# A change to a kernel

A Trainium2 kernel in raw Bass. Each change is traced through the code before it is run; then its result is given, and at the end why.

## The inputs

From the reference program:

~~~python
D_MODEL = 1024
BATCH = 1
SEQ = 512
DEPTH = 2
N_MIXERS = 2
N_GDN_LAYERS = (DEPTH + N_MIXERS - 1) // N_MIXERS
N_MLA_LAYERS = DEPTH // N_MIXERS
GDN_HEADS = 8
GDN_HEAD_DIM = 128
GDN_KEY_DIM = GDN_HEADS * GDN_HEAD_DIM
GDN_VALUE_DIM = GDN_HEADS * GDN_HEAD_DIM
GDN_CONV = 4
GDN_CHUNK = 64
GDN_IN = 2 * GDN_KEY_DIM + 2 * GDN_VALUE_DIM + 2 * GDN_HEADS
MLA_HEADS = 8
MLA_NOPE = 128
MLA_ROPE = 64
MLA_V = 128
MLA_Q_RANK = 384
MLA_KV_RANK = 256
MLA_IN = MLA_Q_RANK + MLA_KV_RANK + MLA_ROPE
ROPE_THETA = 10000.0
Q_BLOCK = 128
D_FF = ((8 * D_MODEL + 3 * 256 - 1) // (3 * 256)) * 256
N_MOD = 6
EPS = 1e-6
DEPTH_2 = 1
RET_HEADS = 4
RET_QK_DIM = 128
RET_V_DIM = 256
RET_CHUNK = 128
ATTN_Q_HEADS = 16
ATTN_KV_HEADS = 2
ATTN_HEAD_DIM = 64
WINDOW = 128
ATTN_BLOCK = 128
D_FF_2 = -(-8 * D_MODEL // (3 * 256)) * 256
RET_QK = RET_HEADS * RET_QK_DIM
RET_V = RET_HEADS * RET_V_DIM
ATTN_Q = ATTN_Q_HEADS * ATTN_HEAD_DIM
ATTN_KV = ATTN_KV_HEADS * ATTN_HEAD_DIM
def setup_inputs(seed=0):
    out = dict(first_inputs(seed))
    for name, value in second_inputs(seed + 1).items():
        if name != "x":
            out[name + "_2"] = value
    return out
def setup_inputs(seed=0):
    import zlib
    import numpy as np
    out = dict(_drawn_inputs(seed))
    spreads = {}
    factors = {'gdn_norm_g': 3.941,
     'mla_q_norm_g': 8.0,
     'mla_kv_norm_g': 7.739,
     'ln1_g_2': 3.765,
     'b_in_2': 2.796,
     'ret_norm_g_2': 8.0,
     'attn_sinks_2': 64.0,
     'ln2_g_2': 12.15,
     'lnf_g_2': 7.718}
    for name, (base, spread) in spreads.items():
        noise = np.random.default_rng([zlib.crc32(name.encode()), seed]).standard_normal(out[name].shape)
        drawn = base * np.exp(spread * noise) if base else spread * noise
        out[name] = __import__('jax').numpy.asarray(drawn.astype(out[name].dtype))
    for name, factor in factors.items():
        out[name] = (out[name] * factor).astype(out[name].dtype)
    return out
~~~

## The kernel

This version passes the check below. Parts that the changes do not touch are left out, as marked.

~~~python
import numpy as np
import concourse.bass as bass
from concourse import mybir
from contextlib import ExitStack
P = 128
DM, T, NT = 1024, 512, 4
KC = DM // P
SLAB = 2048
EPS = 1e-6
DFF = 2816
FA, FB = 16, 6
GH = 8
N_AB, N_GDN, N_OUT = 1, 16, 4
# ... lines 14 to 19 left out
G_GOUT = G_GDN + N_GDN
G_FFN0 = G_GOUT + N_OUT
# ... lines 22 to 27 left out
G_KV = G_GR + N_GR
G_AQ = G_KV + N_KV
G_GA = G_AQ + N_AQ
G_ROUT = G_GA + N_GA
# ... lines 32 to 39 stand in the diff
    V[name] = at[0]
    at[0] += n
for _n, _k in (("c", 8), ("ada_b", 96), ("mix_g", 16), ("ffn_g", 16), ("conv", 96), ("gdn_g", 1), ("a_log", 1),
               ("dt_b", 1), ("q_g", 3), ("kv_g", 2), ("fin_g", 8), ("ln1", 8), ("b_in", 42), ("ret_g", 8),
               ("ln2", 8), ("lnf", 8), ("sink", 16), ("zero", 1), ("kdec", 4), ("freq", 2), ("eps", 1), ("cdec", 4)):
    _vec(_n, _k)
NV = sum((8, 96, 16, 16, 96, 1, 1, 1, 3, 2, 8, 8, 42, 8, 8, 8, 16, 1, 4, 2, 1, 4))
C_ID, C_ONE, C_NEG, C_CAUS = 0, 128, 256, 384
NC_ = 512
class Chain:
    def __init__(self, eng, sem):
        self.eng, self.sem, self.base, self.at, self.i, self.per = eng, sem, 0, 0, None, 0
    def enter(self, i, per):
        self.i, self.per, self.at = i, per, 0
    def leave(self, n):
        assert self.at == self.per, (self.at, self.per)
        self.base, self.at, self.i = self.base + n * self.per, 0, None
    def link(self, ins):
        ins.then_inc(self.sem, 1)
        if self.i is None:
            self.base += 1
            self.eng.wait_ge(self.sem, self.base)
        else:
            self.at += 1
            self.eng.wait_ge(self.sem, self.i * self.per + (self.base + self.at))
class Slab:
    def __init__(self, b, i=None, step=0):
        self.b, self.i, self.step, self.slot = b, i, step, b % 2
    def plus(self, k):
        return self.b + k if self.i is None else self.i * self.step + (self.b + k)
    def prior(self, k=0, times=1):
        n = ((self.b - self.slot) // 2 + k) * times
        return n if self.i is None else self.i * (self.step // 2 * times) + n
    def next(self, k=1):
        return Slab(self.b + k, self.i, self.step)
def at(base, i=None, step=0):
    return base if i is None else i * step + base
def loop(eng, n, body, chain=None, per=0):
    with eng.Fori(0, n) as i:
        if chain:
            chain.enter(i, per)
        body(i)
    if chain:
        chain.leave(n)
def build(nc, slabs, ada, vecs, consts, masks, rope, vbias, pos, xin, out):
    fp32, f32r, i32 = mybir.dt.float32, mybir.dt.float32r, mybir.dt.int32
    ALU, ACT, AX = mybir.AluOpType, mybir.ActivationFunctionType, mybir.AxisListType
    V_, S_, T_ = nc.vector, nc.scalar, nc.tensor
    ctx = ExitStack()
    with ctx:
        def sb(name, shape, dt=fp32, scope=ctx):
            return scope.enter_context(nc.sbuf_tensor(name, shape, dt))
        def sem(name):
            return ctx.enter_context(nc.semaphore(name))
# ... lines 94 to 97 left out
        vec = sb("vec", [P, NV])
        cst = sb("cst", [P, NC_])
        ident, ones, neg, caus = (cst[:, c:c + P] for c in (C_ID, C_ONE, C_NEG, C_CAUS))
        mod = sb("mod", [P, 96])
        eps = vec[:, V["eps"]:V["eps"] + 1]
        gsc = sb("gsc", [P, 4 * KC])
        hH = sb("hH", [P, KC, T], f32r)
        hL = sb("hL", [P, KC, T], f32r)
        small = sb("small", [P, 64])
        posi = sb("posi", [P, T], i32)
        swp = sb("swp", [P, 2 * P])
        D = [ctx.enter_context(nc.psum_tensor(f"D{i}", [P, 2, T], fp32)) for i in range(4)]
        first = ExitStack()
        ctx.enter_context(first)
        adar = [sb(f"adar{s}", [P, SLAB], scope=first) for s in range(2)]
        cact = sb("cact", [P, KC], scope=first)
        gdn = ExitStack()
        lvl = sb("lvl", [P, 7 * P], i32, gdn)
# ... lines 116 to 121 left out
        sq = sb("sq", [P, 4, T], scope=gdn)
# ... lines 123 to 125 left out
        kb = sb("kb", [P, 2, T], scope=gdn)
# ... lines 127 to 133 left out
        go = sb("go", [P, KC, T], scope=gdn)
# ... lines 135 to 140 left out
        nrs = sb("nrs", [P, T], scope=ffn)
# ... lines 142 to 157 left out
        ntm = sb("ntm", [P, 2, T], scope=mla)
# ... lines 159 to 164 left out
        rcos, rsin, acos, asin, intra, qdec, win = (tab[:, k * T:k * T + T] for k in range(7))
# ... lines 166 to 169 left out
        kq = sb("kq", [P, 2, T], scope=blk2)
# ... lines 171 to 177 left out
        rsq = sb("rsq", [P, 2, T], scope=blk2)
        mg = sb("mg", [P, KC, T], scope=blk2)
        blk2.close()
        x_in, slab_in, ada_in = sem("x_in"), [sem("slab_in0"), sem("slab_in1")], [sem("ada_in0"), sem("ada_in1")]
# ... lines 182 to 188 stand in the diff
        aH_ready, aL_ready = sem("aH_ready"), sem("aL_ready")
        out_done = sem("out_done")
        tab_in = sem("tab_in")
        rms_ready, x_added = sem("rms_ready"), sem("x_added")
        fsq_ready, fold_ready, fss_ready = sem("fsq_ready"), sem("fold_ready"), sem("fss_ready")
        def product(pe, s, kc, nt, H, L, between={}):
            pe.wait_ge(lo_ready, s.plus(1))
            if s.b >= 2:
                pe.wait_ge(bank_free[s.slot], s.prior())
# ... lines 198 to 207 left out
        def product_first(pe, s, kc, nt, H, L, ready):
            pe.wait_ge(lo_ready, s.plus(1))
            if s.b >= 2:
                pe.wait_ge(bank_free[s.slot], s.prior())
# ... lines 212 to 220 left out
        def h_batch(pe, hb):
            return lambda k: pe.wait_ge(h_ready, KC * hb + k + 1)
        def product_t(pe, s, kc, H, L, width=2 * P, between={}):
            pe.wait_ge(lo_ready, s.plus(1))
            pe.wait_ge(bank_free[s.slot], s.prior())
# ... lines 226 to 236 left out
        def split_hi(act, s, n=SLAB):
            act.wait_ge(slab_in[s.slot], s.prior(1, 16))
            if s.b >= 2:
                act.wait_ge(slab_done, s.plus(-1))
            S_.activation(hi[s.slot][:, 0:n], raw[s.slot][:, 0:n], ACT.Copy).then_inc(hi_ready, 1)
        def split_lo(dve, s, n=SLAB):
# ... lines 243 to 271 stand in the diff
            if s.b >= 2:
                sp.wait_ge(lo_ready, s.plus(-1))
            sp.dma_start(raw[s.slot][:], slabs[bass.ds(s.plus(0), 1), :, :].rearrange("a p n -> p (a n)")
                         if s.i is not None else slabs[s.b, :, :]).then_inc(slab_in[s.slot], 16)
# ... lines 276 to 283 stand in the diff
                pe.wait_ge(sq_ready, KC * PLAIN.index(n) + c + 1)
                last = T_.matmul(D[2][:, 0, :], ones, nsq[:, c % 2, :], start=(c == 0), stop=(c == KC - 1))
                last.then_inc(sq_used, 1)
        def x_normed(n):
            return lambda eng: eng.wait_ge(xg_ready, KC * n)
        def x_written(eng, g):
            for s in (Slab(g - 1), Slab(g - 2)):
                eng.wait_ge(bank_free[s.slot], s.prior(1))
# ... lines 292 to 295 left out
        def norm_act(act, n, nrs, ntm, shift, to_h=True, then=None):
            if then is not None:
                split_hi(act, Slab(then))
            S_.preload_act_table_set("natural_log_exp_and_others")
            if n in PLAIN:
                act.wait_ge(sq_used, KC * PLAIN.index(n) + KC)
            else:
                act.wait_ge(fss_ready, FINAL.index(n) + 1)
            S_.activation(nrs, D[2][:, 0, :], ACT.Ln, bias=eps).then_inc(rms_ready, 1)
            act.wait_ge(rms_ready, 2 * n + 1)
            S_.activation(nrs, nrs, ACT.Exp, scale=-0.5).then_inc(rms_ready, 1)
            for c in range(KC if to_h else 0):
                act.wait_ge(xg_ready, KC * n + c + 1)
                S_.activation(hH[:, c, :], ntm[:, c % 2, :], ACT.Identity, bias=shift(c)).then_inc(hh_ready, 1)
        def norm_dve(dve, n, hb, nrs, ntm, gain, shift, then=None):
            if then is not None:
                split_lo(dve, Slab(then))
            dve.wait_ge(rms_ready, 2 * n + 2)
            for c in range(KC + 1):
                if c < KC:
                    if c >= 2:
                        dve.wait_ge(h_ready, KC * hb + c - 1)
                    V_.scalar_tensor_tensor(out=ntm[:, c % 2, :], in0=x[:, c, :], scalar=gain(c), in1=nrs,
                                            op0=ALU.mult, op1=ALU.mult).then_inc(xg_ready, 1)
                if c >= 1:
                    dve.wait_ge(hh_ready, KC * hb + c)
                    dve.wait_ge(xg_ready, KC * n + c)
                    V_.scalar_tensor_tensor(out=hL[:, c - 1, :], in0=ntm[:, (c - 1) % 2, :], scalar=shift(c - 1),
                                            in1=hH[:, c - 1, :], op0=ALU.add, op1=ALU.subtract).then_inc(h_ready, 1)
        def norm_x_dve(dve, n, nrs, gain):
            dve.wait_ge(rms_ready, 2 * n + 2)
            for c in range(KC):
                V_.scalar_tensor_tensor(out=x[:, c, :], in0=x[:, c, :], scalar=gain(c), in1=nrs,
                                        op0=ALU.mult, op1=ALU.mult).then_inc(xg_ready, 1)
        def to_h_act(act, src):
            for c in range(KC):
                S_.activation(hH[:, c, :], src[:, c, :], ACT.Copy).then_inc(hh_ready, 1)
        def to_h_dve(dve, hb, src):
            for c in range(KC):
                dve.wait_ge(hh_ready, KC * hb + c + 1)
                V_.tensor_tensor(hL[:, c, :], src[:, c, :], hH[:, c, :], ALU.subtract).then_inc(h_ready, 1)
# ... lines 337 to 345 left out
        def add_dve(dve, base, n, nt, gate):
            def body(i):
                for j in range(2):
                    s = Slab(base + j, i, 2)
                    dve.wait_ge(slab_done, s.plus(1))
# ... lines 351 to 394 left out
        MD = lambda layer, part: 48 * layer + KC * part
        def gain_cols(chain, norm, src, layer, part):
            chain.link(V_.scalar_tensor_tensor(
                out=gsc[:, KC * norm:KC * norm + KC], in0=mod[:, MD(layer, part):MD(layer, part) + KC], scalar=1.0,
                in1=vec[:, V[src] + KC * layer:V[src] + KC * layer + KC], op0=ALU.add, op1=ALU.mult))
        def mod_dve(dve, chain, lo_, hi_, ada_n):
            dve.wait_ge(ada_done, ada_n)
            V_.tensor_tensor(mod[:, lo_:hi_], D[3][:, 1, lo_:hi_], vec[:, V["ada_b"] + lo_:V["ada_b"] + hi_],
                             ALU.add).then_inc(mod_ready, 1)
# ... lines 404 to 408 left out
        def tiles(t_, m=None):
# ... lines 410 to 470 left out
        def gdn_act(act):
            def body(p):
# ... lines 473 to 495 left out
                S_.activation(sq[:, 2:4], ks[:], ACT.Square).then_inc(gg["sq"], 1)
# ... lines 497 to 499 left out
                S_.activation(sq[:], sq[:], ACT.Exp, scale=-0.5).then_inc(gg["rt"], 1)
                conv_done(2)
                s = Slab(G_GDN + 3, p, PAIR)
                act.wait_ge(slab_done, s.plus(1))
                S_.activation(gs[:], D[s.slot][:], ACT.Silu).then_inc(bank_free[s.slot], 1)
                for lv in range(7):
                    for m in range(2 if lv else 0):
                        w("pp", 2 * lv - 1 + m, 12)
                        S_.activation(sq[:, m], D[0][:, m, :], ACT.Copy).then_inc(gg["pb"], 1)
# ... lines 509 to 512 left out
                S_.activation(sq[:, 2:4], D[0][:], ACT.Copy).then_inc(gg["wt"], 1)
# ... lines 514 to 517 left out
                S_.activation(sq[:, 0:2], D[2][:], ACT.Square, scale=P ** -0.5).then_inc(gg["osq"], 1)
                w("oss", 1, 1)
                S_.activation(sq[:, 2:4], D[0][:], ACT.Ln, bias=eps).then_inc(gg["ort"], 1)
                w("ort", 1, 2)
                S_.activation(sq[:, 2:4], sq[:, 2:4], ACT.Exp, scale=-0.5).then_inc(gg["ort"], 1)
            loop(act, GH // 2, body)
        def gdn_dve(dve, chain):
            def body(p):
                L = chain.link
                w = lambda n, k, per: dve.wait_ge(gg[n], at(k, p, per))
                def conv(j):
                    s = Slab(G_GDN + j, p, PAIR)
                    dve.wait_ge(slab_done, s.plus(1))
# ... lines 531 to 569 left out
                V_.tensor_tensor(kb[:], ks[:], kb[:], ALU.mult).then_inc(gg["kbq"], 1)
                V_.tensor_tensor(qd[:], qs[:], eg[:], ALU.mult).then_inc(gg["kbq"], 1)
                w("expd", 1, 1)
                for m in range(2):
                    w("gram", m + 1, 3)
                    V_.scalar_tensor_tensor(out=up[:, m], in0=D[1][:, m, :], scalar=-1.0, in1=dt[:, m], op0=ALU.mult,
                                            op1=ALU.mult).then_inc(gg["up"], 1)
# ... lines 577 to 583 stand in the diff
                V_.tensor_tensor(att[:], D[2][:], dt[:], ALU.mult).then_inc(gg["up"], 1)
                w("kt", 1, 2)
                for m in range(2):
                    h1 = bass.ds(at(m, p, 2), 1)
                    V_.tensor_tensor(tiles(kb, m), tiles(D[0], m), tsc[:, 3, :, h1].to_broadcast([P, NT, P]), ALU.mult)
# ... lines 589 to 592 left out
                for m in range(2):
                    h1 = bass.ds(at(m, p, 2), 1)
                    last = V_.tensor_tensor(tiles(vs, m), tiles(D[1], m),
                                            tsc[:, 1, :, h1].to_broadcast([P, NT, P]), ALU.mult)
# ... lines 597 to 603 stand in the diff
                for t in range(NT - 1):
                    w("stp", t + 1, NT - 1)
                    for m in range(2):
                        if t == 0:
# ... lines 608 to 617 left out
                V_.tensor_tensor(go[:, bass.ds(at(0, p, 2), 2), :], sq[:, 2:4], gs[:], ALU.mult).then_inc(gg["of"], 1)
            loop(dve, GH // 2, body, chain, 3 * 3 + 4)
        def gdn_pe(pe):
            def body(p):
                w = lambda n, k, per: pe.wait_ge(gg[n], at(k, p, per))
                blk = lambda t_, b: t_[:, b // NT, (b % NT) * P:(b % NT) * P + P]
                heads = [range(m * NT, m * NT + NT) for m in range(2)]
# ... lines 625 to 631 left out
                def squares(a):
                    w("sq", a + 1, 2)
                    if a:
                        w("rt", 1, 3)
                    else:
                        w("dif", 1, 1)
                    for m in range(2):
# ... lines 639 to 645 stand in the diff
                along(att)
                product(pe, slab(1), KC, 2, hH, hL, {8: gc_rows})
                ada_at(0)
                product(pe, slab(2), KC, 2, hH, hL, {8: lambda: squares(0)})
                ada_at(1)
                product(pe, slab(3), KC, 2, hH, hL, {4: lambda: squares(1)})
                ada_at(2)
                pe.wait_ge(bank_free[slab(2).slot], slab(2).prior(1))
# ... lines 654 to 662 left out
                pe.wait_ge(bank_free[slab(3).slot], slab(3).prior(1))
# ... lines 664 to 736 left out
        def linear_pe(pe, base, n, kc, nt, H, L, ready, ada_base=None):
            per = 2 if ada_base is None else 4
            def body(i):
                for j in range(per):
                    s = Slab(base + j + (per if i is not None else 0), i, per)
                    if i is None and j == 0:
                        product_first(pe, s, kc, nt, H, L, ready)
# ... lines 744 to 750 stand in the diff
            hidden = lambda off: lambda k: pe.wait_ge(aL_ready, 11 * f + off + k // 2 + 1) if k % 2 == 0 else None
            linear_pe(pe, base, N_GUA, KC, 2, hH, hL, h_batch(pe, hb), ada_base)
            linear_pe(pe, base + N_GUA, N_DNA, FA, 1, aH, aL, hidden(0))
            base += N_GUA + N_DNA
            linear_pe(pe, base, N_GUB, KC, 2, hH, hL, h_batch(pe, hb))
            final_pe(pe, base + N_GUB, FB, aH, aL, hidden(FA // 2), n)
        def ffn_act(act, base, f, nf):
            for ng, nd in ((N_GUA, N_DNA), (N_GUB, N_DNB)):
                def body(i):
                    s = Slab(base, i, 2)
                    act.wait_ge(slab_done, s.plus(1))
# ... lines 762 to 764 left out
                    act.wait_ge(bank_free[u.slot], u.prior(1))
                    S_.activation(aH[:, bass.ds(at(0, i, 2), 2), :], af[:], ACT.Copy).then_inc(aH_ready, 1)
# ... lines 767 to 773 left out
        def ffn_dve(dve, base, f, gate):
            for part, (ng, nd) in enumerate(((N_GUA, N_DNA), (N_GUB, N_DNB))):
                def body(i):
# ... lines 777 to 779 left out
                    dve.wait_ge(slab_done, u.plus(1))
                    dve.wait_ge(bank_free[s.slot], s.prior(1))
                    V_.tensor_tensor(af[:], sg[:], D[u.slot][:], ALU.mult).then_inc(bank_free[u.slot], 1)
                    dve.wait_ge(aH_ready, at(11 * f + part * FA // 2 + 1, i, 1))
                    two = bass.ds(at(0, i, 2), 2)
                    V_.tensor_tensor(aL[:, two, :], af[:], aH[:, two, :], ALU.subtract).then_inc(aL_ready, 1)
# ... lines 786 to 792 left out
        ms = {n: sem("m_" + n) for n in ("ang", "trig", "sq", "ss", "rs", "cn", "cH", "cL", "ksw", "kr", "sw", "qr", "sc",
# ... lines 794 to 814 left out
        def mla_in_pe(pe):
# ... lines 816 to 818 left out
            for c in range(5):
                pe.wait_ge(ms["sq"], c + 1)
# ... lines 821 to 825 left out
        def mla_in_act(act):
            for j in range(N_MIN):
                s = Slab(G_MIN + j)
                act.wait_ge(slab_done, s.plus(1))
# ... lines 830 to 958 left out
        def mla_dve(dve, chain, hb):
            def body(p):
# ... lines 961 to 980 left out
                        V_.tensor_scalar(mxs[:, u:u + 1], mxs[:, u:u + 1], -MS, None, ALU.mult).then_inc(ms["mx"], 1)
# ... lines 982 to 991 left out
                two = bass.ds(at(0, p, 2), 2)
# ... lines 993 to 998 left out
        pairs = lambda ap: ap.unsqueeze(1).to_broadcast([P, 2, T])
# ... lines 1000 to 1079 left out
        def ret_dve(dve, chain):
            def body(i):
                L = chain.link
                for m in range(2):
# ... lines 1084 to 1129 left out
                    two = bass.ds(at(2 * m, i, 4), 2)
                    V_.tensor_tensor(rL[:, two, :], ry[:], rH[:, two, :], ALU.subtract).then_inc(rs_["L"], 1)
# ... lines 1132 to 1138 left out
        def merge_act(act, base, bias0):
            def body(i):
                s = Slab(base, i, 2)
                u = s.next()
                act.wait_ge(slab_done, s.plus(1))
# ... lines 1144 to 1147 left out
                act.wait_ge(bank_free[u.slot], u.prior(1))
                split_hi(act, u.next(2))
            loop(act, N_OUT, body)
        def merge_dve(dve, chain, base, add):
            def body(i):
# ... lines 1153 to 1155 left out
                dve.wait_ge(slab_done, u.plus(1))
                dve.wait_ge(bank_free[s.slot], s.prior(1))
                two = mg[:, bass.ds(at(0, i, 2), 2), :]
                if add:
                    chain.link(V_.tensor_tensor(tm2[:], qk[:], D[u.slot][:], ALU.mult))
                    V_.tensor_tensor(two, two, tm2[:], ALU.add).then_inc(bank_free[u.slot], 1)
                else:
                    V_.tensor_tensor(two, qk[:], D[u.slot][:], ALU.mult).then_inc(bank_free[u.slot], 1)
                split_lo(dve, u.next(2))
            loop(dve, N_OUT, body, chain, int(add))
        as_ = {n: sem("a_" + n) for n in ("sw", "kk", "stage", "qr", "sc", "mx", "ex", "pn", "tr", "pt", "pv", "H", "L")}
        kks, kst, av, vst, ptb = rg, qde, rvt, rst[:, 0, :].rearrange("p (t n) -> p t n", t=NT), ka
        four = lambda t_: t_[:].rearrange("p a (b n) -> p (a b) n", b=2)
        AS = 64 ** -0.5
        AU = 4
        def kv_pe(pe):
            s = Slab(G_KV)
            product(pe, s, KC, 2, hH, hL)
            pe.wait_ge(bank_free[s.slot], s.prior(1))
            for e in range(2):
                last = T_.matmul(D[2][:, e, :], swp[:, 0:P], qk[:, e, :], start=True, stop=True)
            last.then_inc(as_["sw"], 1)
            product_t(pe, s.next(), KC, hH, hL, P)
        def kv_act(act):
            s = Slab(G_KV)
            act.wait_ge(slab_done, s.plus(1))
# ... lines 1182 to 1185 left out
        def kv_dve(dve, chain):
            s = Slab(G_KV)
            dve.wait_ge(as_["sw"], 1)
            rope_dve(chain, kks, qk, acos, asin).then_inc(as_["kk"], 1)
            split_lo(dve, s.next(2))
            dve.wait_ge(slab_done, s.plus(2))
            V_.tensor_tensor(av[:, :, 0:P], D[s.next().slot].rearrange("p a (b n) -> p (a b) n", b=2)[:, :, 0:P],
                             vb[:, 8 * P:9 * P].unsqueeze(1).to_broadcast([P, NT, P]),
                             ALU.add).then_inc(bank_free[s.next().slot], 1)
            dve.wait_ge(as_["kk"], 1)
            dve.wait_ge(bank_free[s.next().slot], s.next().prior(1))
        sco, prb = (ry, tm2), (rsq, qk)
        amx, asum, aes = ([small[:, c + 4 * k:c + 4 * k + 4] for k in range(2)] for c in (24, 32, 40))
        def swa_pe(pe):
            def body(i):
                pe.wait_ge(as_["stage"], at(1, i, 1))
                for j in range(2):
                    w = lambda n, k=1, per=1: pe.wait_ge(as_[n], at(j * per + k, i, 2 * per))
                    s = Slab(G_AQ + j, i, 2)
                    pe.wait_ge(bank_free[s.slot], s.prior(1))
                    for e in range(2):
                        last = T_.matmul(D[2][:, e, :], swp[:, 0:P], qk[:, e, :], start=True, stop=True)
                    last.then_inc(as_["sw"], 1)
                    def scores(v):
                        if v:
# ... lines 1211 to 1222 stand in the diff
                        if v:
                            w("pt", v, AU)
                        for b in range(NT):
                            for k in range(2):
                                last = T_.transpose(four(D[2])[:, b, k * P:k * P + P],
                                                    four(prb[v % 2])[:, b, k * P:k * P + P], ident)
# ... lines 1229 to 1241 stand in the diff
                    turn(0)
                    values(0)
                    scores(3)
                    turn(1)
# ... lines 1246 to 1254 left out
            pe.wait_ge(as_["L"], 4)
        def swa_act(act):
            def body(i):
                for j in range(2):
                    w = lambda n, k=1, per=1: act.wait_ge(as_[n], at(j * per + k, i, 2 * per))
                    s = Slab(G_AQ + j, i, 2)
                    act.wait_ge(slab_done, s.plus(1))
                    for e in range(2):
                        last = S_.activation(qk[:, e, :], D[s.slot][:, e, :], ACT.Identity,
                                             bias=b_col(26 + 2 * j + e, i, 4))
# ... lines 1265 to 1271 stand in the diff
                            w("tr", v - 1, AU)
# ... lines 1273 to 1279 stand in the diff
                            exps(v + 1)
                        w("tr", v + 1, AU)
                        if v:
                            w("pv", v, AU)
                        S_.activation(ptb[:], D[2][:], ACT.Copy).then_inc(as_["pt"], 1)
                    w("pv", AU, AU)
                    S_.activation(rH[:, bass.ds(at(2 * j, i, 4), 2), :], D[s.slot][:], ACT.Copy).then_inc(as_["H"], 1)
            split_hi(act, Slab(G_AQ + 1))
            loop(act, 2, body)
        def swa_dve(dve, chain):
            def body(i):
                L = chain.link
                V_.tensor_copy(kst[:], kks[:, bass.ds(i, 1), :].rearrange("p a n -> p (a n)"))
                V_.tensor_scalar(vst, av[:, :, bass.ds(at(0, i, 64), 64)], 1.0, None,
                                 ALU.mult).then_inc(as_["stage"], 1)
                for j in range(2):
                    w = lambda n, k=1, per=1: dve.wait_ge(as_[n], at(j * per + k, i, 2 * per))
                    s = Slab(G_AQ + j, i, 2)
                    dve.wait_ge(bank_free[s.slot], s.prior(1))
                    dve.wait_ge(as_["sw"], at(j + 2, i, 2))
                    rope_dve(chain, kq, qk, acos, asin).then_inc(as_["qr"], 1)
# ... lines 1301 to 1319 stand in the diff
                            maxima(v + 1)
                        k = v % 2
                        w("ex", v + 1, AU)
                        L(V_.tensor_tensor(asum[k], asum[k], aes[k], ALU.add))
                        L(V_.reciprocal(asum[k], asum[k]))
                        V_.tensor_tensor(four(prb[k]), four(prb[k]), asum[k].unsqueeze(2).to_broadcast([P, NT, 2 * P]),
                                         ALU.mult).then_inc(as_["pn"], 1)
                        if v == 0:
                            split_lo(dve, s.next(2))
                    w("H")
# ... lines 1330 to 1336 stand in the diff
        zero = lambda c: vec[:, V["zero"]:V["zero"] + 1]
# ... lines 1338 to 1354 stand in the diff
                    for j in range(per):
                        load_slab(sp, Slab(g + j, i, per))
                        for _ in range(ada_per[j]):
                            load_ada(sp, Slab(a + k, i, sum(ada_per)))
                            k += 1
                loop(sp, n, body)
            def alone(g, n):
                def body(i):
                    for j in range(2):
                        load_slab(sp, Slab(g + j, i, 2))
                loop(sp, n // 2, body)
                if n % 2:
                    load_slab(sp, Slab(g + n - 1))
# ... lines 1368 to 1375 stand in the diff
            sp.dma_start(vb[:], vbias[0:1, :].to_broadcast([P, 9 * P])).then_inc(tab_in, 16)
            alone(G_RET + 1, N_SLABS + 1 - (G_RET + 1))
            sp.wait_ge(xg_ready, 8 * KC)
            sp.dma_start(out[:, :, :], x[:]).then_inc(out_done, 16)
# ... lines 1380 to 1390 stand in the diff
            final_pe(pe, G_GOUT, KC, hH, hL, h_batch(pe, 1), 0)
            ffn_pe(pe, G_FFN0, 0, 2, 1, ADA0 + GH // 2 * ADA_P)
            mla_in_pe(pe)
            mla_pe(pe, 4)
            final_pe(pe, G_MOUT, KC, hH, hL, h_batch(pe, 4), 2)
# ... lines 1396 to 1405 left out
        def _(pool):
            chain = Chain(pool, pool_chain)
            pool.wait_ge(cact_ready, 1)
            ada_pool(pool, chain)
        @block.scalar
# ... lines 1411 to 1421 stand in the diff
            to_h_act(act, go)
            split_hi(act, Slab(G_GOUT + 1))
            final_act(act, G_GOUT, 0)
            norm_act(act, 1, nrs[:], af, col(mod, MD(0, 3)), then=G_FFN0 + 1)
            ffn_act(act, G_FFN0, 0, 1)
# ... lines 1427 to 1434 left out
            for c in range(KC):
                act.wait_ge(xg_ready, KC * 4 + c + 1)
# ... lines 1437 to 1446 left out
            norm_act(act, 6, nrs[:], af, zero, then=G_FFN2 + 1)
            ffn_act(act, G_FFN2, 2, 5)
            norm_act(act, 7, nrs[:], None, None, to_h=False)
        @block.vector
        def _(dve):
# ... lines 1452 to 1477 stand in the diff
            mla_in_dve(dve, chain)
            split_lo(dve, Slab(G_MLA + 1))
            mla_dve(dve, chain, 4)
            final_dve(dve, G_MOUT, gate_col(1, 2), 2)
            norm_dve(dve, 3, 5, nrs[:], af, col(gsc, 3 * KC), col(mod, MD(1, 3)), G_FFN1 + 1)
# ... lines 1483 to 1510 left out
def _slabs(i):
# ... lines 1512 to 1536 left out
    k0, k1 = w[:, 4096:4160], w[:, 4160:4224]
# ... lines 1538 to 1547 left out
def _vectors(i):
    col = lambda a: np.ascontiguousarray(a).reshape(-1, P).T
# ... lines 1550 to 1585 left out
def _rope_tables():
# ... lines 1587 to 1590 left out
    for half in (64, 32):
# ... lines 1592 to 1601 left out
    win = [cur, none, prev, cur]
# ... lines 1603 to 1626 left out
~~~

## The check

Each version is built for the chip and then run in the instruction-level simulator with its race detector on. The run must end, and the outputs must be finite and agree with the reference within bounds. A version can fail by a data race, a semaphore race, a deadlock, NaN or inf, wrong values, a read of memory that it has not written, or a refusal by the build. The simulator fills memory that was never written with NaN and refuses most reads of bytes that still belong to an earlier tile.

## Change 1, to the kernel above

~~~diff
--- before.py
+++ after.py
@@ -32,8 +32,8 @@
 G_FFN2 = G_ROUT + N_OUT
 N_SLABS = G_FFN2 + N_FFN
 ADA_L = 24
-ADA0 = 8
-ADA_V = 160
+ADA_SKEW = 4
+ADA0 = 8 - ADA_SKEW
 ADA_P = 8
 V = {}
 def _vec(name, n, at=[0]):
@@ -182,7 +182,8 @@
         hi_ready, lo_ready, slab_done = sem("hi_ready"), sem("lo_ready"), sem("slab_done")
         bank_free = [sem("bank_free0"), sem("bank_free1")]
         ada_done, mod_ready, cact_ready = sem("ada_done"), sem("mod_ready"), sem("cact_ready")
-        ada_sum, ada_sum_v, pool_chain, vec_in = sem("ada_sum"), sem("ada_sum_v"), sem("pool_chain"), sem("vec_in")
+        ada_sum, pool_chain, vec_in, lvl_in = sem("ada_sum"), sem("pool_chain"), sem("vec_in"), sem("lvl_in")
+        go_in, go_done = [sem("go_in0"), sem("go_in1")], sem("go_done")
         act_chain, dve_chain = sem("act_chain"), sem("dve_chain")
         sq_ready, sq_used, ssq_ready, xg_ready = sem("sq_ready"), sem("sq_used"), sem("ssq_ready"), sem("xg_ready")
         hh_ready, h_ready = sem("hh_ready"), sem("h_ready")
@@ -243,29 +244,79 @@
             dve.wait_ge(hi_ready, s.plus(1))
             V_.tensor_tensor(lo[s.slot][:, 0:n], raw[s.slot][:, 0:n], hi[s.slot][:, 0:n],
                              ALU.subtract).then_inc(lo_ready, 1)
-        def ada_chunks(eng, E, chain, a, cols, done):
-            r3 = adar[a.slot].rearrange("p (k n) -> p k n", k=KC)[:, :, cols]
-            eng.wait_ge(ada_in[a.slot], a.prior(1, 16))
-            chain.link(E.tensor_tensor(r3, r3, cact[:].unsqueeze(2).to_broadcast([P, KC, cols.stop - cols.start]),
-                                       ALU.mult))
+        def ada_chunks(pool, chain, a):
+            r3 = adar[a.slot].rearrange("p (k n) -> p k n", k=KC)
+            pool.wait_ge(ada_in[a.slot], a.prior(1, 16))
+            chain.link(nc.gpsimd.tensor_tensor(r3, r3, cact[:].unsqueeze(2).to_broadcast([P, KC, 2 * P]), ALU.mult))
             for n in (4, 2, 1):
-                last = E.tensor_tensor(r3[:, 0:n], r3[:, 0:n], r3[:, n:2 * n], ALU.add)
+                last = nc.gpsimd.tensor_tensor(r3[:, 0:n], r3[:, 0:n], r3[:, n:2 * n], ALU.add)
                 if n > 1:
                     chain.link(last)
-            last.then_inc(done, 1)
+            last.then_inc(ada_sum, 1)
         def ada_pool(pool, chain):
-            for a in range(ADA0):
-                ada_chunks(pool, nc.gpsimd, chain, Slab(a), slice(ADA_V, 2 * P), ada_sum)
             def body(i):
                 for j in range(2):
-                    ada_chunks(pool, nc.gpsimd, chain, Slab(ADA0 + j, i, 2), slice(0, 2 * P), ada_sum)
-            loop(pool, (2 * ADA_L - ADA0) // 2, body, chain, 6)
+                    ada_chunks(pool, chain, Slab(ADA0 + j, i, 2))
+            loop(pool, (2 * ADA_L - 8) // 2, body, chain, 6)
+        ADA_FIRST = ((0, 4), (1, 5), (2, 6), (3, 7))
+        first_bank = (D[1][:, 0, 0:4], D[1][:, 1, 0:4], D[2][:, 1, 0:4], D[3][:, 0, 0:4])
+        first_mod = lambda t_, o, g: t_[:, o:o + 2 * KC].rearrange("p (a c) -> p a c", a=2)[:, :, 2 * g:2 * g + 2]
+        def ada_first_pe(pe):
+            pe.wait_ge(cact_ready, 1)
+            for g in range(4):
+                for h in range(2):
+                    a = Slab(g // 2 * 2 + h)
+                    if g % 2:
+                        pe.wait_ge(go_in[h], a.prior(1, 16))
+                        w3 = go[:, 4 * h:4 * h + 4, :].rearrange("p c t -> p (c t)")
+                    else:
+                        pe.wait_ge(ada_in[h], a.prior(1, 16))
+                        w3 = adar[h]
+                    for m in range(2):
+                        for k in range(KC):
+                            last = T_.matmul(first_bank[g][:, 2 * h + m:2 * h + m + 1],
+                                             w3[:, (2 * k + m) * P:(2 * k + m + 1) * P], cact[:, k:k + 1],
+                                             start=(k == 0), stop=(k == KC - 1))
+                    last.then_inc(go_done if g % 2 else ada_done, 1)
+        def load_first(sp, g):
+            for h in range(2):
+                src = ada[ADA_FIRST[g][h], :, :]
+                if g % 2:
+                    if g > 1:
+                        sp.wait_ge(go_done, h + 1)
+                    sp.dma_start(go[:, 4 * h:4 * h + 4, :].rearrange("p c t -> p (c t)"), src).then_inc(go_in[h], 16)
+                else:
+                    if g > 1:
+                        sp.wait_ge(ada_done, h + 1)
+                    sp.dma_start(adar[h][:], src).then_inc(ada_in[h], 16)
+        def norm_first_dve(dve, chain, nrs, ntm):
+            dve.wait_ge(rms_ready, 2)
+            for g in range(4):
+                dve.wait_ge(go_done if g % 2 else ada_done, g // 2 * 2 + 2)
+                chain.link(V_.tensor_tensor(first_mod(mod, 0, g),
+                                            first_bank[g].rearrange("p (a c) -> p a c", a=2),
+                                            first_mod(vec, V["ada_b"], g), ALU.add))
+                chain.link(V_.scalar_tensor_tensor(
+                    out=gsc[:, 2 * g:2 * g + 2], in0=mod[:, KC + 2 * g:KC + 2 * g + 2], scalar=1.0,
+                    in1=vec[:, V["mix_g"] + 2 * g:V["mix_g"] + 2 * g + 2], op0=ALU.add, op1=ALU.mult))
+                for c in (2 * g, 2 * g + 1):
+                    if c >= 2:
+                        dve.wait_ge(h_ready, c - 1)
+                    V_.scalar_tensor_tensor(out=ntm[:, c % 2, :], in0=x[:, c, :], scalar=gsc[:, c:c + 1], in1=nrs,
+                                            op0=ALU.mult, op1=ALU.mult).then_inc(xg_ready, 1)
+                for c in (2 * g, 2 * g + 1):
+                    dve.wait_ge(hh_ready, c + 1)
+                    dve.wait_ge(xg_ready, c + 1)
+                    V_.scalar_tensor_tensor(out=hL[:, c, :], in0=ntm[:, c % 2, :], scalar=mod[:, c:c + 1],
+                                            in1=hH[:, c, :], op0=ALU.add, op1=ALU.subtract).then_inc(h_ready, 1)
+                if g == 2:
+                    split_lo(dve, Slab(0))
         def ada_pe(pe, a, wait_mod=0):
             if wait_mod:
                 pe.wait_ge(mod_ready, wait_mod)
             pe.wait_ge(ada_sum, a.plus(1))
             for m in range(2):
-                last = T_.matmul(D[3][:, 1, bass.ds(at(2 * a.b + m, a.i, 2 * a.step), 1)],
+                last = T_.matmul(D[3][:, 1, bass.ds(at(2 * (a.b + ADA_SKEW) + m, a.i, 2 * a.step), 1)],
                                  adar[a.slot][:, m * P:(m + 1) * P], ones[:, 0:1], start=True, stop=True)
             last.then_inc(ada_done, 1)
         def load_slab(sp, s):
@@ -276,8 +327,8 @@
         def load_ada(sp, a):
             if a.b >= 2:
                 sp.wait_ge(ada_done, a.plus(-1))
-            sp.dma_start(adar[a.slot][:], ada[bass.ds(a.plus(0), 1), :, :].rearrange("a p n -> p (a n)")
-                         if a.i is not None else ada[a.b, :, :]).then_inc(ada_in[a.slot], 16)
+            sp.dma_start(adar[a.slot][:], ada[bass.ds(a.plus(ADA_SKEW), 1), :, :].rearrange("a p n -> p (a n)")
+                         ).then_inc(ada_in[a.slot], 16)
         PLAIN, FINAL = (0, 5), (1, 2, 3, 4, 6, 7)
         def norm_pe(pe, n, nsq, chunks=range(KC)):
             for c in chunks:
@@ -577,7 +628,7 @@
                     if m == 0:
                         L(V_.tensor_copy(zi[:].rearrange("p m (t n) -> p (m t) n", t=NT), over(ident, 2 * NT)))
                 for m in range(2):
-                    dve.wait_ge(x_in, 48)
+                    dve.wait_ge(lvl_in, 16)
                     w("up", m + 1, 3)
                     V_.copy_predicated(half_t(zi, m), over(lvl[:, 0:P]), half_t(up, m)).then_inc(gg["xx"], 1)
                 w("gram", 3, 3)
@@ -597,7 +648,7 @@
                 last.then_inc(gg["ktv"], 1)
                 for lv in range(1, 7):
                     for m in range(2):
-                        dve.wait_ge(x_in, 48)
+                        dve.wait_ge(lvl_in, 16)
                         w(f"qq{lv}", m + 1, 2)
                         V_.copy_predicated(half_t(xi, m), over(lvl[:, lv * P:lv * P + P]),
                                            half_t(D[1], m)).then_inc(gg["xx"], 1)
@@ -639,7 +690,7 @@
                         last = T_.matmul(D[2][:, m, :], ones, sq[:, 2 * a + m, :], start=True, stop=True)
                     last.then_inc(gg["ssq"], 1)
                 slab = lambda j: Slab(G_GDN + j, p, PAIR)
-                ada_at = lambda j: ada_pe(pe, Slab(ADA0 + j, p, ADA_P), 1)
+                ada_at = lambda j: ada_pe(pe, Slab(ADA0 + j, p, ADA_P))
                 product(pe, slab(0), KC, 2, hH, hL)
                 w("of", 1, 1)
                 w("sel", 1, 1)
@@ -744,7 +795,7 @@
                     else:
                         product(pe, s, kc, nt, H, L)
                     if per == 4 and j % 2:
-                        ada_pe(pe, Slab(ada_base + j // 2 + (2 if i is not None else 0), i, 2), 2)
+                        ada_pe(pe, Slab(ada_base + j // 2 + (2 if i is not None else 0), i, 2), 1)
             body(None)
             loop(pe, n // per - 1, body)
         def ffn_pe(pe, base, f, hb, n, ada_base=None):
@@ -1211,12 +1262,14 @@
                             w("mx", v, AU)
                         else:
                             w("qr")
-                        m, hh = divmod(v, 2)
-                        half = slice(64 * hh, 64 * hh + 64)
-                        for b in range(NT):
+                        m, bp = divmod(v, 2)
+                        for e in range(2):
+                            b = 2 * bp + e
                             k0 = max(b - 1, 0) * P
-                            last = T_.matmul(four(D[3])[:, b, :], kq[half, m, b * P:b * P + P],
-                                             kst[half, k0:k0 + 2 * P], start=True, stop=True)
+                            for hh in range(2):
+                                half = slice(64 * hh, 64 * hh + 64)
+                                last = T_.matmul(four(D[3])[:, 2 * hh + e, :], kq[half, m, b * P:b * P + P],
+                                                 kst[half, k0:k0 + 2 * P], start=True, stop=True)
                         last.then_inc(as_["sc"], 1)
                     def turn(v):
                         w("pn", v + 1, AU)
@@ -1229,13 +1282,16 @@
                         last.then_inc(as_["tr"], 1)
                     def values(v):
                         w("pt", v + 1, AU)
-                        m, hh = divmod(v, 2)
-                        for b in range(NT):
+                        m, bp = divmod(v, 2)
+                        for e in range(2):
+                            b = 2 * bp + e
                             k0 = max(b - 1, 0)
                             for k in range(2 if b else 1):
-                                last = T_.matmul(D[s.slot][64 * hh:64 * hh + 64, m, b * P:b * P + P],
-                                                 vst[:, k0 + k, 0:64], four(ptb)[:, b, k * P:k * P + P],
-                                                 start=(k == 0), stop=(k == (1 if b else 0)))
+                                for hh in range(2):
+                                    last = T_.matmul(D[s.slot][64 * hh:64 * hh + 64, m, b * P:b * P + P],
+                                                     vst[:, k0 + k, 0:64],
+                                                     four(ptb)[:, 2 * hh + e, k * P:k * P + P],
+                                                     start=(k == 0), stop=(k == (1 if b else 0)))
                         last.then_inc(as_["pv"], 1)
                     product(pe, s.next(), KC, 2, hH, hL, {5: lambda: scores(0), 10: lambda: scores(1),
                                                           15: lambda: scores(2)})
@@ -1265,7 +1321,6 @@
                     last.then_inc(bank_free[s.slot], 1)
                     split_hi(act, s.next(2))
                     def exps(v):
-                        sink = vec[:, bass.ds(at(V["sink"] + 4 * j + v, i, 8), 1)]
                         k = v % 2
                         w("mx", v + 1, AU)
                         if v >= 2:
@@ -1273,7 +1328,7 @@
                         for b in range(NT):
                             S_.activation(four(prb[k])[:, b, :], four(sco[k])[:, b, :], ACT.Exp,
                                           bias=amx[k][:, b:b + 1], accum_out=asum[k][:, b:b + 1])
-                        S_.activation(aes[k], amx[k], ACT.Exp, bias=sink).then_inc(as_["ex"], 1)
+                        S_.activation(aes[k], aes[k], ACT.Exp).then_inc(as_["ex"], 1)
                     exps(0)
                     for v in range(AU):
                         if v < AU - 1:
@@ -1301,19 +1356,27 @@
                     w("qr")
                     w1 = win[:, 2 * P:4 * P]
                     def maxima(v):
-                        sink = vec[:, bass.ds(at(V["sink"] + 4 * j + v, i, 8), 1)]
                         k = v % 2
+                        m, bp = divmod(v, 2)
                         w("sc", v + 1, AU)
                         if v >= 2:
                             w("ex", v - 1, AU)
                         sc4 = four(sco[k])
-                        V_.scalar_tensor_tensor(out=sc4[:, 0, :], in0=four(D[3])[:, 0, :], scalar=AS,
-                                                in1=win[:, 0:2 * P], op0=ALU.mult, op1=ALU.add)
-                        L(V_.scalar_tensor_tensor(out=sc4[:, 1:4, :], in0=four(D[3])[:, 1:4, :], scalar=AS,
-                                                  in1=w1.unsqueeze(1).to_broadcast([P, 3, 2 * P]), op0=ALU.mult,
-                                                  op1=ALU.add))
+                        if bp == 0:
+                            L(V_.scalar_tensor_tensor(out=sco[k][:], in0=D[3][:], scalar=AS, in1=pairs(win),
+                                                      op0=ALU.mult, op1=ALU.add))
+                        else:
+                            L(V_.scalar_tensor_tensor(out=sc4, in0=four(D[3]), scalar=AS,
+                                                      in1=w1.unsqueeze(1).to_broadcast([P, 4, 2 * P]), op0=ALU.mult,
+                                                      op1=ALU.add))
                         L(V_.reduce_max(amx[k], sc4, AX.X))
-                        V_.tensor_scalar(amx[k], amx[k], sink, -1.0, ALU.max, ALU.mult).then_inc(as_["mx"], 1)
+                        two = lambda t_: t_.rearrange("p (h e) -> p h e", h=2)
+                        heads = lambda t_, o: t_[:, bass.ds(at(o + 4 * j + 2 * m, i, 8), 2)].unsqueeze(2).to_broadcast(
+                            [P, 2, 2])
+                        L(V_.scalar_tensor_tensor(out=two(amx[k]), in0=two(amx[k]), scalar=-1.0,
+                                                  in1=heads(small, 48), op0=ALU.mult, op1=ALU.min))
+                        V_.tensor_tensor(two(aes[k]), two(amx[k]), heads(vec, V["sink"]),
+                                         ALU.add).then_inc(as_["mx"], 1)
                     maxima(0)
                     for v in range(AU):
                         if v < AU - 1:
@@ -1330,7 +1393,8 @@
                     two = bass.ds(at(2 * j, i, 4), 2)
                     V_.tensor_tensor(rL[:, two, :], D[s.slot][:], rH[:, two, :], ALU.subtract).then_inc(as_["L"], 1)
             split_lo(dve, Slab(G_AQ + 1))
-            loop(dve, 2, body, chain, 2 * (1 + 4 * AU))
+            chain.link(V_.tensor_scalar(small[:, 48:64], vec[:, V["sink"]:V["sink"] + 16], -1.0, None, ALU.mult))
+            loop(dve, 2, body, chain, 2 * (1 + 5 * AU))
         block = ctx.enter_context(nc.Block())
         gate_col = lambda layer, part: lambda c: mod[:, bass.ds(c + MD(layer, part), 1)]
         col = lambda t_, o: lambda c: t_[:, o + c:o + c + 1]
@@ -1338,17 +1402,16 @@
         @block.sync
         def _(sp):
             sp.dma_start(vec[:], vecs[:, :]).then_inc(vec_in, 16)
-            load_ada(sp, Slab(0))
-            load_ada(sp, Slab(1))
             sp.dma_start(cst[:], consts[:, :]).then_inc(x_in, 16)
             sp.dma_start(x[:], xin[:, :, :]).then_inc(x_in, 16)
-            sp.dma_start(lvl[:], masks[:, :]).then_inc(x_in, 16)
+            for g in range(3):
+                load_first(sp, g)
             load_slab(sp, Slab(0))
+            load_first(sp, 3)
+            load_slab(sp, Slab(1))
+            sp.dma_start(lvl[:], masks[:, :]).then_inc(lvl_in, 16)
             sp.dma_start(posi[:], pos[0:1, :].to_broadcast([P, T])).then_inc(tab_in, 16)
             sp.dma_start(swp[:], rope[:, 0:2 * P]).then_inc(tab_in, 16)
-            for a in range(2, ADA0):
-                load_ada(sp, Slab(a))
-            load_slab(sp, Slab(1))
             def both(g, a, n, per, ada_per):
                 def body(i):
                     k = 0
@@ -1368,8 +1431,9 @@
             both(2, ADA0, GH // 2, PAIR, (0, 1, 2, 5))
             alone(2 + N_GDN, N_OUT)
             ada1 = ADA0 + GH // 2 * ADA_P
-            both(G_FFN0 + 1, ada1, (2 * ADA_L - ada1) // 2, 4, (0, 1, 0, 1))
-            g = G_FFN0 + 1 + 2 * (2 * ADA_L - ada1)
+            left = 2 * ADA_L - ADA_SKEW - ada1
+            both(G_FFN0 + 1, ada1, left // 2, 4, (0, 1, 0, 1))
+            g = G_FFN0 + 1 + 2 * left
             alone(g, G_RET + 1 - g)
             x_written(sp, G_RET)
             sp.dma_start(tab[:], rope[:, 2 * P:2 * P + TAB]).then_inc(tab_in, 16)
@@ -1380,11 +1444,9 @@
             sp.wait_ge(out_done, 16)
         @block.tensor
         def _(pe):
-            pe.wait_ge(x_in, 48)
+            pe.wait_ge(x_in, 32)
             norm_pe(pe, 0, sq)
-            for a in range(ADA0):
-                pe.wait_ge(ada_sum_v, a + 1)
-                ada_pe(pe, Slab(a))
+            ada_first_pe(pe)
             product_first(pe, Slab(G_AB), KC, 2, hH, hL, h_batch(pe, 0))
             rows_pe(pe)
             gdn_pe(pe)
@@ -1411,11 +1473,17 @@
         def _(act):
             act.wait_ge(vec_in, 16)
             S_.activation(cact[:], vec[:, V["c"]:V["c"] + KC], ACT.Silu).then_inc(cact_ready, 1)
-            act.wait_ge(x_in, 48)
+            act.wait_ge(x_in, 32)
             for c in range(KC):
                 square(act, 0, sq, c)
-            split_hi(act, Slab(0))
-            norm_act(act, 0, kb[:, 0, :], sq[:, 2:4], col(mod, MD(0, 0)), then=1)
+            norm_act(act, 0, kb[:, 0, :], None, None, to_h=False)
+            for c in range(KC):
+                if c == 6:
+                    split_hi(act, Slab(0))
+                act.wait_ge(xg_ready, c + 1)
+                S_.activation(hH[:, c, :], sq[:, 2 + c % 2, :], ACT.Identity,
+                              bias=mod[:, c:c + 1]).then_inc(hh_ready, 1)
+            split_hi(act, Slab(1))
             rows_act(act)
             gdn_act(act)
             act.wait_ge(gg["of"], GH // 2 + 1)
@@ -1452,26 +1520,21 @@
             chain = Chain(dve, dve_chain)
             dve.wait_ge(vec_in, 16)
             dve.wait_ge(cact_ready, 1)
-            for a in range(ADA0):
-                ada_chunks(dve, V_, chain, Slab(a), slice(0, ADA_V), ada_sum_v)
-            dve.wait_ge(x_in, 48)
-            split_lo(dve, Slab(0))
-            mod_dve(dve, chain, 0, 2 * KC, ADA0)
-            dve.wait_ge(mod_ready, 1)
-            gain_cols(chain, 0, "mix_g", 0, 1)
-            norm_dve(dve, 0, 0, kb[:, 0, :], sq[:, 2:4], col(gsc, 0), col(mod, MD(0, 0)), 1)
+            dve.wait_ge(x_in, 32)
+            norm_first_dve(dve, chain, kb[:, 0, :], sq[:, 2:4])
+            split_lo(dve, Slab(1))
             rows_dve(dve, chain)
             gdn_dve(dve, chain)
             mod_dve(dve, chain, 2 * KC, 6 * KC, ADA0 + GH // 2 * ADA_P)
-            dve.wait_ge(mod_ready, 2)
+            dve.wait_ge(mod_ready, 1)
             gain_cols(chain, 1, "ffn_g", 0, 4)
             to_h_dve(dve, 1, go)
             split_lo(dve, Slab(G_GOUT + 1))
             final_dve(dve, G_GOUT, gate_col(0, 2), 0)
             norm_dve(dve, 1, 2, nrs[:], af, col(gsc, KC), col(mod, MD(0, 3)), G_FFN0 + 1)
             ffn_dve(dve, G_FFN0, 0, gate_col(0, 5))
-            mod_dve(dve, chain, 6 * KC, 12 * KC, 2 * ADA_L)
-            dve.wait_ge(mod_ready, 3)
+            mod_dve(dve, chain, 6 * KC, 12 * KC, 2 * ADA_L - ADA_SKEW)
+            dve.wait_ge(mod_ready, 2)
             gain_cols(chain, 2, "mix_g", 1, 1)
             gain_cols(chain, 3, "ffn_g", 1, 4)
             norm_dve(dve, 2, 3, mrs[:], ntm, col(gsc, 2 * KC), col(mod, MD(1, 0)), G_MIN + 1)
~~~

### Trace

1. Hunks in order.
 - Constants: `ADA_V` goes, `ADA_SKEW = 4` comes, `ADA0` falls from 8 to 4.
 - Semaphores: `ada_sum_v` goes; `lvl_in`, `go_in` (two) and `go_done` come.
 - `ada_chunks`/`ada_pool`: only the Pool loop remains, on full width; the eight unrolled chunks go. `ada_first_pe`, `load_first` and `norm_first_dve` are new, using `adar`, `go`, D[1], D[2][:,1], D[3][:,0], `mod`, `gsc`, `hL`.
 - `ada_pe`: output column uses `a.b + ADA_SKEW`; its wait line is context.
 - `load_ada`: row is skewed.
 - Two waits on `x_in` 48 become `lvl_in` 16.
 - `ada_at` loses its `mod_ready` wait; `linear_pe` waits `mod_ready` 1 in place of 2.
 - `swa_*`: a unit becomes two heads by two blocks; sinks go through `small[:, 48:64]` and `aes`; the chain period becomes 2*(1+5*AU).
 - Sync, tensor, scalar and vector blocks: a new prelude, and `x_in` waits of 32.

2. First loads. `load_first(0)` fills `adar[0]`, `adar[1]` with rows 0 and 4; `load_first(1)` fills the two halves of `go` with rows 1 and 5. Each half is 4*512 = 2048 floats, equal to SLAB. `load_first(2)` waits `ada_done` 1 and 2, `load_first(3)` waits `go_done` 1 and 2. PE waits `a.prior(1, 16)`: 16 for Slab(0), Slab(1), then 32 for Slab(2), Slab(3). Each reload is issued only after PE has finished with the half, so no two DMAs share a count in flight. This handshake holds.

3. PE prelude operands. Weights are `w3[:, (2k+m)*P ...]`, a [128,128] fp32 SBUF operand, with `cact[:, k:k+1]` moving, into one PSUM column. `cact_ready` is waited on. Is accumulation safe with four groups in one bank? Each group of eight matmuls ends before the next `start` begins. The Trainium skill's PSUM page says the first-matmul flag clears the bits and not the data, so finished columns survive.

4. Bank collisions. Group 0 is D[1][:,0], group 1 D[1][:,1], group 2 D[2][:,1], group 3 D[3][:,0]: four different banks. DVE reads group g after `ada_done` or `go_done` reaches 2 or 4, the last increment of that group; PE then writes other banks. ACT's Ln reads D[2][:,0], again separate. Nothing collides here.

5. Norm order. DVE group 0 writes `ntm` 0 and 1 (xg 1, 2); ACT writes `hH` 0 and 1 (hh 1, 2); DVE then writes `hL`. For c=2, DVE waits `h_ready` 1, which follows `hh_ready` 1, so the overwrite of `ntm[:,0]` comes after both readers. `mod` and `gsc` are linked through the chain before use, and ACT's read of `mod` follows `xg_ready`. At g=2 DVE runs `split_lo(Slab(0))`, needing `hi_ready` 1; ACT issues that split at c=6 after `xg_ready` 6, which is already given. SP loads slab 0 before `load_first(3)`. The prelude runs to its end as far as printed lines show.

6. After the prelude: `ada_done` = 4 (groups 0 and 2, two halves each), `go_done` = 4. The next `ada` index is `ADA0` = 4, row 4+4 = 8, output columns 2*(4+4) = 16 and 17. Rows 0 to 7 are covered by the prelude, so rows and columns line up. `load_ada` for a=4 waits `ada_done` 3, for a=5 waits 4: both are met. Pool waits `ada_in[0]` at (4//2+1)*16 = 48, the third load of that slot. This also lines up.

7. Does `ada_sum` line up as well? Pool is its only producer: `last.then_inc(ada_sum, 1)` in `ada_chunks`, called only in the loop starting at `Slab(ADA0 + j, i, 2)`. In the earlier version the eight unrolled chunks put 8 into `ada_sum` before the loop, so a wait for a+1 was exact. Those chunks are removed. The new PE prelude increments only `go_done` or `ada_done`; `norm_first_dve` increments neither.

8. Consumer: `pe.wait_ge(ada_sum, a.plus(1))`. First trip, p=0, j=0: `Slab(4, p, 8)`, `plus(1)` = 5. Pool after a=4 gives 1, after a=5 gives 2. Reaching 5 needs a=6, 7 and 8 as well.

9. Can Pool get there? For a=6, SP runs `sp.wait_ge(ada_done, a.plus(-1))`, that is 5. `ada_done` stands at 4 and its fifth increment is from `ada_pe` for a=4, the one that waits for `ada_sum` 5. Pool for a=6 waits `ada_in[0]` at 64, and only 48 is reached. So PE waits on Pool, Pool on SP's DMA, SP on PE. The sync engine's queue offers no way round, since the wait precedes the DMA.

10. Could an omitted line add to `ada_sum`? Omitted lines are unchanged. In the earlier version Pool alone gave 8+40 = 48 increments and waits ran up to a+1 = 48 for a=47, so another increment would have let PE pass before its sum was ready. The last PE wait now is for a=43, `ada_sum` 44, while Pool's whole loop makes 40: the shortage of four remains even without the slot limit.

11. Is the point reached? `gdn_pe` calls `ada_at(0)` after `product(pe, slab(1), ...)` at p=0, unconditionally. The load count per trip is `(0, 1, 2, 5)`, so SP reaches a=6 with the third slab of the same trip. The lines of `rows_pe` are left out; they were passing, and no line printed moves their inputs unsafely. Any leftover `x_in` 48 wait in them would also be a hang.

12. Mask waits: `lvl` is loaded with `lvl_in` 16 and both readers wait for it. `mod_ready` renumbering: one increment from each of two `mod_dve` calls, waits 1 and 2, consistent. The `mod_dve` total `2*ADA_L - ADA_SKEW` = 44 equals 4+40 `ada_done` increments, consistent.

13. Window attention: `scores` sends row tile hh to bank hh of D[3], so the two row tiles use different banks. In `values`, hh selects different quadrants, so the interleaved `start` flags do not clear each other. The sink value becomes min(-max, -sink), then plus sink, then Exp, which is the same number. Links per unit are 3 in `maxima` and 2 after it, 5, matching the period. Nothing fails there, and it lies after the stall.

14. Weighing: the `ada_sum` offset is certain on every schedule and lies in the first trip of the first mixer. No earlier race or build refusal was found. The forecast is that PE stops at `ada_sum` >= 5 with Pool at 2, SP stops at `ada_done` >= 5 with PE at 4, and the run never ends.

Verdict before the run: it deadlocks (chance of passing: 3 in 100).

### Result

The version deadlocked.

~~~text
DeadlockException: Deadlock detected!
simulate(): machine quiescent with 9 timeline(s) still parked — deadlock:
  Core 0: PE waits for PL, PL waits for SP, SP waits for PE.
  The program has branches, so an instruction said to be still to come may never run.
  Core 0: PE is stuck at I-10449 (FusedRegOps, just before kernel.py:319): ada_sum (Sem113) is 2 and must be >= 5. PL I-6736 (TensorTensor, kernel.py:252) adds 1 on each pass of its loop, and PL is stuck in that loop at I-6722; 1 more instruction would add to it.
  Core 0: PL is stuck at I-6722 (TensorTensor, kernel.py:250): ada_in0 (Sem103) is 48 and must be >= 64. SP I-108 (DMACopy, kernel.py:330) adds 16 on each pass of its loop, and SP is stuck in that loop at I-10422; 4 more instructions would add to it.
  Core 0: SP is stuck at I-10422 (FusedRegOps, just before kernel.py:330): ada_done (Sem110) is 4 and must be >= 5. PE I-719 (Matmult, kernel.py:319) would add 1, but comes 3 instructions after I-10449, where PE is stuck; 11 more instructions would add to it.
  Core 0: ACT is stuck at I-6857 (Activation, kernel.py:531): g_ssq (Sem142) is 0 and must be >= 1. PE I-751 (Matmult, kernel.py:690) would add 1, but comes 32 instructions after I-10449, where PE is stuck; 1 more instruction would add to it.
~~~

## Trying a fix

Steps 7 to 9 found this ring: PE needs `ada_sum` (Sem113) 5 and has 2, PL needs `ada_in0` 64 and has 48, SP needs `ada_done` 5 and has 4. The repair must make `ada_pe` count Pool's sums from `ADA0`, in both loops.

~~~diff
--- before.py
+++ after.py
@@ -315,5 +315,5 @@
             if wait_mod:
                 pe.wait_ge(mod_ready, wait_mod)
-            pe.wait_ge(ada_sum, a.plus(1))
+            pe.wait_ge(ada_sum, a.plus(1 - ADA0))
             for m in range(2):
                 last = T_.matmul(D[3][:, 1, bass.ds(at(2 * (a.b + ADA_SKEW) + m, a.i, 2 * a.step), 1)],
~~~

Index 4 now waits for sum 1 and index 43 for sum 40, which is all that Pool makes. `ada_done` starts the loop at 4, so the reload waits and the `mod_dve` totals 36 and 44 still fit. No new increment or space is used. The risk is a second fault behind the stall, in the regrouped window attention or in a left-out line that still waits for `x_in` 48. The printed counts there agree, so a pass is likely. Chance of passing: 88 in 100.

The patched version passed the check.

The run confirms that the patched waits break the ring and that the regrouped window attention behind the stall agrees with the reference; the patched version was not run on a chip. The patch cures the fault: every wait in `ada_pe` still requires the sum of its own chunk, so no order is added and no part of the change is given up. No other printed line waits on `ada_sum`.

## Why change 1 failed

The target of a semaphore wait must not be reached before the awaited work is done, and its remaining producers must be able to reach it without anything that the engine that waits does only after that wait; the rule comes from the code. Earlier the unrolled `for a in range(ADA0)` in `ada_pool` gave one increment for each chunk before the loop, which made `a.plus(1)` exact. A chip would be expected to hang too (not run): the Trainium skill's page on debugging hangs names unsatisfiable semaphore waits as a cause.

The trace in hindsight. The cause was right. Steps 7 and 8 decided it, and step 9 closed the cycle. Step 10's total also recounts. Step 11 rested on the left-out lines of `rows_pe`; the result settles that doubt, since PE reached the `ada_sum` wait. Step 10 inferred from the passing kernel that no left-out line adds to `ada_sum`; the message names one Pool instruction and counts one more, which fits the two chunks (`for j in range(2)`) in Pool's loop body. The patched version passed, which bears out steps 12 and 13 on the counts and the attention behind the stall.

To carry over. When a change removes early increments of a semaphore, or rebases the loop index from which its wait targets are computed, recount every absolute wait target on it from the producers that remain, for the first and last trip, and follow the buffer-reuse waits to see whether the producer can run ahead far enough.
